# A change to a kernel

A Trainium2 kernel in Tile. Each change is traced through the code before it is run; then its result is given, and at the end why.

## The inputs

From the reference program:

~~~python
D_MODEL = 1024
BATCH = 1
SEQ = 1024
DEPTH = 2
CHUNK = 64
RMS_EPS = 1e-6
M_HEADS = 4
M_HEAD_DIM = D_MODEL // 4
M_WIDTH = M_HEADS * M_HEAD_DIM
CONV_K = 4
P_GROUPS = 4
P_WINDOWS = (2, 4, 8, 16)
P_GROUP_DIM = D_MODEL // 4
P_WIDTH = P_GROUPS * P_GROUP_DIM
A_IN = 3 * M_WIDTH + 2 * M_HEADS + 2 * P_WIDTH
A_OUT_IN = M_WIDTH + P_WIDTH
C_HEADS = 8
QK_NOPE = 128
QK_ROPE = 64
QK_HEAD = QK_NOPE + QK_ROPE
V_HEAD = 128
Q_LORA = 384
KV_LORA = 256
C_WIDTH = C_HEADS * V_HEAD
C_IN = Q_LORA + KV_LORA + QK_ROPE + C_WIDTH
ROPE_THETA = 10000.0
Q_BLOCK = 128
N_A = (DEPTH + 1) // 2
N_C = DEPTH // 2
kernel_name = 'hybrid_mlstm_pool_mla_stream'
_drawn_inputs = setup_inputs
def setup_inputs(seed: int = 0) -> dict:
    key = jax.random.key(seed)
    ks = list(jax.random.split(key, 32))
    f32 = jnp.float32
    def normal(shape, scale):
        return jax.random.normal(ks.pop(), shape, f32) * scale
    def gain(shape):
        return 1.0 + normal(shape, 0.02)
    x = normal((BATCH, SEQ, D_MODEL), 1.0)
    offsets = jax.random.randint(ks.pop(), (BATCH, 1), 0, 64) * CHUNK
    positions = (offsets + jnp.arange(SEQ)[None, :]).astype(jnp.int32)
    a_b_if = jnp.concatenate([normal((N_A, M_HEADS), 0.1),
                              jnp.linspace(3.0, 6.0, M_HEADS)[None, :] + normal((N_A, M_HEADS), 0.1)], axis=-1)
    return {
        'x': x,
        'positions': positions,
        'a_norm_g': gain((N_A, D_MODEL)),
        'a_w_in': normal((N_A, D_MODEL, A_IN), D_MODEL ** -0.5),
        'a_b_if': a_b_if,
        'a_conv_w': normal((N_A, CONV_K, M_WIDTH), CONV_K ** -0.5),
        'a_conv_b': normal((N_A, M_WIDTH), 0.02),
        'a_w_q': normal((N_A, M_HEADS, M_HEAD_DIM, M_HEAD_DIM), M_HEAD_DIM ** -0.5),
        'a_w_k': normal((N_A, M_HEADS, M_HEAD_DIM, M_HEAD_DIM), M_HEAD_DIM ** -0.5),
        'a_w_v': normal((N_A, M_HEADS, M_HEAD_DIM, M_HEAD_DIM), M_HEAD_DIM ** -0.5),
        'a_head_norm_g': gain((N_A, M_WIDTH)),
        'a_skip': gain((N_A, M_WIDTH)),
        'a_pool_w': normal((N_A, P_GROUPS, P_GROUP_DIM, P_GROUP_DIM), P_GROUP_DIM ** -0.5),
        'a_pool_scale': 1.0 + normal((N_A, P_WIDTH), 0.1),
        'a_w_out': normal((N_A, A_OUT_IN, D_MODEL), A_OUT_IN ** -0.5),
        'c_norm_g': gain((N_C, D_MODEL)),
        'c_w_in': normal((N_C, D_MODEL, C_IN), D_MODEL ** -0.5),
        'c_q_norm_g': gain((N_C, Q_LORA)),
        'c_kv_norm_g': gain((N_C, KV_LORA)),
        'c_w_uq': normal((N_C, Q_LORA, C_HEADS * QK_HEAD), Q_LORA ** -0.5),
        'c_w_ukv': normal((N_C, KV_LORA, C_HEADS * (QK_NOPE + V_HEAD)), KV_LORA ** -0.5),
        'c_qn_g': gain((N_C, QK_HEAD)),
        'c_kn_g': gain((N_C, QK_HEAD)),
        'c_w_out': normal((N_C, C_WIDTH, D_MODEL), C_WIDTH ** -0.5),
    }
def setup_inputs(seed=0):
    import zlib
    import numpy as np
    out = dict(_drawn_inputs(seed))
    spreads = {}
    factors = {'a_norm_g': 3.109,
     'a_conv_b': 4.9,
     'a_head_norm_g': 8.0,
     'a_skip': 8.0,
     'c_norm_g': 8.0,
     'c_q_norm_g': 8.0,
     'c_kv_norm_g': 8.0,
     'c_qn_g': 8.0,
     'c_kn_g': 8.0}
    for name, (base, spread) in spreads.items():
        noise = np.random.default_rng([zlib.crc32(name.encode()), seed]).standard_normal(out[name].shape)
        drawn = base * np.exp(spread * noise) if base else spread * noise
        out[name] = __import__('jax').numpy.asarray(drawn.astype(out[name].dtype))
    for name, factor in factors.items():
        out[name] = (out[name] * factor).astype(out[name].dtype)
    return out
~~~

## The kernel

This version passes the check below. Parts that the changes do not touch are left out, as marked.

~~~python
import numpy as np
from contextlib import ExitStack
import concourse.bacc as bacc
import concourse.bass as bass
import concourse.tile as tile
from concourse import mybir
from concourse.bass_utils import run_bass_kernel_spmd
from concourse.masks import make_identity
F32 = mybir.dt.float32
F32R = mybir.dt.float32r
I32 = mybir.dt.int32
AF = mybir.ActivationFunctionType
ALU = mybir.AluOpType
PSUM = bass.MemoryType.PSUM
DRAM = bass.MemoryType.DRAM
AX = mybir.AxisListType
P = 128
S = 1024
D = 1024
NT = S // P
KD = D // P
HALF = 512
EPS = 1e-6
M_HEADS = 4
HD = 256
WINDOWS = (2, 4, 8, 16)
C_HEADS = 8
NOPE = 128
ROPE = 64
QKH = NOPE + ROPE
QL = 384
KVL = 256
QL_T = QL // P
KVL_T = KVL // P
A_XM, A_OM, A_GATE, A_ZM, A_XP, A_ZP = 0, 1024, 2048, 2056, 3080, 4104
C_CQ, C_CKV, C_KPE, C_Z = 0, QL, QL + KVL, QL + KVL + ROPE
# ... lines 37 to 43 stand in the diff
TRI = (0, 512, 896, 1152, 1280)
def _parts(value, bits, n):
    from fractions import Fraction
    out = []
    rest = value
    top = 0
    while Fraction(2) ** (top + 1) <= rest:
        top += 1
    lsb = top - bits + 1
    for _ in range(n):
        unit = Fraction(2) ** lsb
        q = int(rest / unit)
        out.append(float(q * unit))
        rest -= q * unit
        lsb -= bits
    return out
def _two_pi():
    from fractions import Fraction
    digits = "6.28318530717958647692528676655900576839433879875021164194988918461563281"
    whole, frac = digits.split(".")
    return Fraction(int(whole + frac), 10 ** len(frac))
def hybrid(tc, ins, consts, out, dbg=None):
    nc = tc.nc
    ctx = ExitStack()
    with ctx:
        _hybrid(ctx, tc, nc, ins, consts, out, dbg)
def _hybrid(ctx, tc, nc, ins, consts, out, dbg):
    V, A, G, T, SY = nc.vector, nc.scalar, nc.gpsimd, nc.tensor, nc.sync
    x_in = ins["x"][0]
    out_d = out[0]
    def pool(name, bufs=1, **kw):
        return tc.tile_pool(name=name, bufs=bufs, reuse_waits="tile", **kw)
    cp = ctx.enter_context(tc.tile_pool(name="const", bufs=1))
    dp = ctx.enter_context(tc.tile_pool(name="dram", bufs=1, space=DRAM))
    pmm = ctx.enter_context(tc.tile_pool(name="pmm", bufs=5, space=PSUM))
    ptr = ctx.enter_context(tc.tile_pool(name="ptr", bufs=3, space=PSUM))
    y_d = dp.tile([2 * D, S], F32, name="y_d")
    x1_d = dp.tile([S, D], F32, name="x1_d")
    rr_d = dp.tile([M_HEADS, 2, TRI[4]], F32, name="rr_d")
    z_d = dp.tile([D, S], F32, name="z_d")
    oz_d = dp.tile([D, S], F32, name="oz_d")
    rk_d = dp.tile([C_HEADS, S], F32, name="rk_d")
    ident = cp.tile([P, P], F32, name="ident")
    make_identity(nc, ident)
    identr = cp.tile([P, P], F32R, name="identr")
    V.tensor_copy(identr[:], ident[:])
# ... lines 90 to 92 left out
    pieces = []
    def add_rows(name, ap, n):
        nonlocal at
        pieces.append((at, n, ap))
        col[name] = at
        at += n
    add_rows("conv_w", ins["a_conv_w"][0].rearrange("c (k p) -> (c k) p", p=P), 32)
    add_rows("conv_b", ins["a_conv_b"].rearrange("o (k p) -> (o k) p", p=P), 8)
    add_rows("head_g", ins["a_head_norm_g"].rearrange("o (k p) -> (o k) p", p=P), 8)
    add_rows("skip", ins["a_skip"].rearrange("o (k p) -> (o k) p", p=P), 8)
    add_rows("pool_s", ins["a_pool_scale"].rearrange("o (k p) -> (o k) p", p=P), 8)
    add_rows("c_norm_g", ins["c_norm_g"].rearrange("o (k p) -> (o k) p", p=P), 8)
    add_rows("q_norm_g", ins["c_q_norm_g"].rearrange("o (k p) -> (o k) p", p=P), QL_T)
    add_rows("kv_norm_g", ins["c_kv_norm_g"].rearrange("o (k p) -> (o k) p", p=P), KVL_T)
    add_rows("qn_g", ins["c_qn_g"][:, 0:NOPE], 1)
    add_rows("kn_g", ins["c_kn_g"][:, 0:NOPE], 1)
    cols = cp.tile([P, P], F32, name="cols")
    def load_columns():
        G.memset(rows[:], 0.0)
        for r0, n, ap in pieces:
            SY.dma_start(rows[r0:r0 + n, :], ap)
# ... lines 114 to 116 left out
    def gcol(name, i=0):
        c = col[name] + i
        return cols[:, c:c + 1]
    def split(hi, lo, src, hi_eng="pool"):
        if hi_eng == "pool":
            i = G.tensor_scalar(hi, src, 1.0, 1.0, ALU.mult, ALU.mult)
        elif hi_eng == "act":
            i = A.copy(hi, src)
        else:
            i = V.tensor_copy(hi, src)
        return i, V.tensor_tensor(lo, src, hi.bitcast(F32), ALU.subtract)
    def split_scaled(hi, lo, src, scale):
        A.activation(hi, src, AF.Copy if isinstance(scale, float) else AF.Identity, scale=scale)
        V.scalar_tensor_tensor(lo, src, scale, hi.bitcast(F32), ALU.mult, ALU.subtract)
    def split_psum(hi, lo, src):
        A.copy(hi, src)
        V.tensor_tensor(lo, src, hi.bitcast(F32), ALU.subtract)
    def mm3(acc, terms, start=True, stop=True):
        n = len(terms)
        for i, ((lh, ll), (rh, rl)) in enumerate(terms):
            T.matmul(acc, lh, rh, start=start and i == 0, stop=False)
            T.matmul(acc, lh, rl, start=False, stop=False)
            T.matmul(acc, ll, rh, start=False, stop=stop and i == n - 1)
    wpool = {}
    def wload(shape, src, hi_eng="pool", own=None, into=None):
        n = int(np.prod(shape[1:]))
        queue = wpool.get("queue", SY)
        wp, WN, nst, nsp = wpool["now"] if own is None else own
        sp_, nst = wpool.get("stage", (wp, nst)) if own is None else (wp, nst)
        st = sp_.tile([P, WN], F32, name="w_st", tag="w_st", bufs=nst)
        if into is not None:
            flat = "p k n -> p (k n)"
            queue.dma_start(st[:, :n].rearrange("p (k n) -> p k n", n=shape[2]), src)
            split(into[0][:].rearrange(flat), into[1][:].rearrange(flat), st[:, :n], hi_eng)
            return into
        hi = wp.tile([P, WN], F32R, name="w_hi", tag="w_hi", bufs=nsp)
        lo = wp.tile([P, WN], F32R, name="w_lo", tag="w_lo", bufs=nsp)
        if len(shape) == 3:
            sv = st[:, :n].rearrange("p (k n) -> p k n", n=shape[2])
            hv = hi[:, :n].rearrange("p (k n) -> p k n", n=shape[2])
            lv = lo[:, :n].rearrange("p (k n) -> p k n", n=shape[2])
        else:
            sv, hv, lv = st[:, :n], hi[:, :n], lo[:, :n]
        queue.dma_start(sv, src)
        insts = split(hi[:, :n], lo[:, :n], st[:, :n], hi_eng)
        if wpool.pop("behind", None):
            for i in insts:
                tc.keep_in_program_order(i)
        return hv, lv
    def rstd_of(dst, ssq, n):
        V.tensor_scalar(dst, ssq, 1.0 / n, EPS, ALU.mult, ALU.add)
        shape = list(dst.shape)
        G.tensor_tensor(dst, dst, mhalf[:shape[0], 0:1].to_broadcast(shape), ALU.pow)
# ... lines 170 to 188 left out
    def om_weights(h):
        width = HD + (8 if h == M_HEADS - 1 else 0)
        c0 = A_OM + h * HD
        res = []
        for kk in range(2):
            wh, wl = wload([P, 4, width], w_in[kk * 512:(kk + 1) * 512, c0:c0 + width].rearrange("(k p) n -> p k n", p=P))
# ... lines 195 to 199 left out
        ps = pmm.tile([P, 512], F32, name="om_ps", tag="mm")
# ... lines 201 to 207 left out
    with pool("xload") as tp:
# ... lines 209 to 217 left out
        ws = om_weights(M_HEADS - 1)
# ... lines 219 to 226 left out
        def x_norm(j):
            xt = xts[j]
            rs = tp.tile([P, 1], F32, name="x_rs", tag="x_rs", bufs=4)
            sq = tp.tile([P, D], F32, name="x_sq", tag="x_sq", bufs=1)
# ... lines 231 to 233 left out
        def x_turn(j):
            xt = xts[j]
            js = slice(j * P, (j + 1) * P)
# ... lines 237 to 255 left out
    def feat_pieces(c0, use, w=None):
        wh, wl = w or feat_w(c0)
        for half in range(2):
# ... lines 259 to 263 left out
    def run(gen, n=10 ** 6):
        for _ in range(n):
            if next(gen, gen) is gen:
                return
# ... lines 268 to 324 left out
        for half in range(2):
# ... lines 326 to 331 left out
    def zm_pieces(h, xcs, ws=(None, None)):
# ... lines 333 to 363 left out
        ps = ptr.tile([P, 512], F32, name="g_ps", tag="tr")
# ... lines 365 to 429 left out
    class Chunk:
# ... lines 431 to 440 left out
        def v(self, xhl, wv):
            xh, xl = xhl
            vh = hb.tile([P, 4, HD + 2], F32R, name="vh", tag="vh", bufs=1)
            vl = hb.tile([P, 4, HD + 2], F32R, name="vl", tag="vl", bufs=1)
            V.tensor_copy(vh[:, :, HD:HD + 2], vones[:].unsqueeze(1).broadcast_to([P, 4, 2]))
            V.tensor_copy(vl[:, :, HD:HD + 2], vzero[:].unsqueeze(1).broadcast_to([P, 4, 2]))
            for jj in range(2):
                ps = pmm.tile([P, 512], F32, name="v_ps", tag="mm")
                for j2 in range(2):
                    js = slice((2 * jj + j2) * P, (2 * jj + j2 + 1) * P)
                    mm3(ps[:, j2 * HD:(j2 + 1) * HD],
                        [((xh[:, k, js], xl[:, k, js]), (wv[0][:, k, :], wv[1][:, k, :])) for k in range(2)])
                pv = ps[:].rearrange("p (j d) -> p j d", d=HD)
                split_psum(vh[:, 2 * jj:2 * jj + 2, 0:HD], vl[:, 2 * jj:2 * jj + 2, 0:HD], pv)
            self.vh, self.vl = vh, vl
        def kq(self, chl, wk, wq):
            ch, cl = chl
# ... lines 458 to 475 left out
        def decay(self):
            h, c, rb = self.h, self.c, self.rb
            for i in range(4):
                tr = slice(TRI[i], TRI[i + 1])
# ... lines 480 to 482 left out
        def scores(self):
# ... lines 484 to 486 left out
            for i in range(4):
                n = HALF - i * P
                ks = slice(i * P, (i + 1) * P)
                tr = slice(TRI[i], TRI[i + 1])
# ... lines 491 to 494 left out
        def update(self):
            h, kf, vh, vl = self.h, self.kf, self.vh, self.vl
# ... lines 497 to 515 left out
        def outputs(self, sig):
            h, c, sh, sl_, vh, vl, qh, ql = self.h, self.c, self.sh, self.sl, self.vh, self.vl, self.qh, self.ql
            self.hs = hs = hb.tile([P, 4, HD], F32, name="hs", tag="hs", bufs=1)
            ssq = hb.tile([P, 4], F32, name="h_ssq", tag="h_ssq", bufs=2)
            for j in range(4):
# ... lines 521 to 528 left out
                if self.state is not None:
                    sth, stl = self.state
                    pi = pmm.tile([P, 512], F32, name="i_ps", tag="mm")
                    js = slice(j * P, (j + 1) * P)
# ... lines 533 to 542 left out
                sq = hb.tile([P, HD], F32, name="h_sq", tag="h_sq", bufs=1)
# ... lines 544 to 560 left out
    for h in reversed(range(M_HEADS)):
# ... lines 562 to 573 left out
        else:
            sig = new_sig()
            ws = om_weights(h)
# ... lines 577 to 618 left out
    w_out = ins["a_w_out"][0]
    octx = ExitStack()
# ... lines 621 to 637 left out
    wo = [load_wo(0, 0)]
# ... lines 639 to 649 left out
    def norm_stats(tp, srcs):
        ssq = tp.tile([P, 4], F32, name="nt_ssq", tag="nt_ssq", bufs=2)
        for j, xt in enumerate(srcs):
            sq = tp.tile([P, D], F32, name="nt_sq", tag="nt_sq", bufs=1)
# ... lines 654 to 658 left out
    def norm_turn(srcs, gname, hi_of, lo_of):
        for k in range(KD):
# ... lines 661 to 663 left out
            split_scaled(hi_of(k), lo_of(k), ps[:], gcol(gname, k))
    halves = []
    def x1_turn(half):
        hs_ = slice(half * HALF, (half + 1) * HALF)
        norm_turn([t[:] for t in halves[half]], "c_norm_g", lambda k: x1h[:, k, hs_], lambda k: x1l[:, k, hs_])
    for half in range(2):
        if half == 1:
            sctx.close()
            del wpool["stage"]
            x1p = x1n_ctx.enter_context(pool("x1n"))
            x1h = x1p.tile([P, KD, S], F32R, name="x1h")
            x1l = x1p.tile([P, KD, S], F32R, name="x1l")
        x1t = []
        halves.append(x1t)
        for ch in range(2):
            cs = slice(ch * HALF, (ch + 1) * HALF)
            pss = []
            for j in range(4):
                ps = pmm.tile([P, 512], F32, name="o_ps", tag="mm")
                pss.append(ps)
            for n in range(8):
# ... lines 685 to 687 left out
                wh, wl = wo.pop(0) if wo else load_wo(n, ch)
                if ch == 0 and n >= 4:
                    j = 4 * half + n - 4
                    xt = op.tile([P, D], F32, name="x1t", tag="x1t", bufs=8)
                    SY.dma_start(xt[:], x_in[j * P:(j + 1) * P, :])
                    x1t.append(xt)
                for j in range(4):
                    js = slice(j * P, (j + 1) * P)
                    mm3(pss[j][:], [((yh[:, k, js], yl[:, k, js]), (wh[:, k, :], wl[:, k, :])) for k in range(2)],
                        start=n == 0, stop=n == 7)
                if half == 0 and ch == 1:
                    load_y(1, n)
            for j in range(4):
                V.tensor_tensor(x1t[j][:, cs], pss[j][:], x1t[j][:, cs], ALU.add)
            if half == 1 and ch == 0:
                x1_turn(0)
        for j in range(4):
            rowsl = slice((4 * half + j) * P, (4 * half + j + 1) * P)
            SY.dma_start(x1_d[rowsl, :], x1t[j][:])
            if dbg and "x1" in dbg:
                SY.dma_start(dbg["x1"][rowsl, :], x1t[j][:])
        norm_stats(op, [t[:] for t in x1t])
    yctx.close()
    w_c = ins["c_w_in"][0]
    CW = C_Z // 2
    cctx = ExitStack()
    cin = cctx.enter_context(pool("cin"))
    u = cin.tile([P, NT, C_Z], F32, name="u", bufs=1)
    def u_weights(c0):
        ws = []
        for k0 in range(0, KD, 3):
            kn = min(3, KD - k0)
            wh, wl = wload([P, kn, CW], w_c[k0 * P:(k0 + kn) * P, c0:c0 + CW].rearrange("(k p) n -> p k n", p=P))
            ws += [(wh[:, k, :], wl[:, k, :]) for k in range(kn)]
        return ws
    def u_tiles(c0, ws, js):
        for j in js:
            sl = slice(j * P, (j + 1) * P)
            ps = pmm.tile([P, 512], F32, name="u_ps", tag="mm")
            mm3(ps[:, 0:CW], [((x1h[:, k, sl], x1l[:, k, sl]), ws[k]) for k in range(KD)])
            A.copy(u[:, j, c0:c0 + CW], ps[:, 0:CW])
    ws = u_weights(0)
    u_tiles(0, ws, range(0, 4))
    x1_turn(1)
    octx.close()
    lc = ctx.enter_context(pool("lc", side="right"))
    cqh = lc.tile([P, QL_T, S], F32R, name="cqh")
    cql = lc.tile([P, QL_T, S], F32R, name="cql")
    ckh = lc.tile([P, KVL_T, S], F32R, name="ckh")
    ckl = lc.tile([P, KVL_T, S], F32R, name="ckl")
    kroh = lc.tile([P, S], F32R, name="kroh")
    krol = lc.tile([P, S], F32R, name="krol")
    sskpe = lc.tile([P, NT], F32, name="sskpe")
    cgq = lc.tile([P, NT, ROPE], F32, name="cgq")
    sgq = lc.tile([P, NT, ROPE], F32, name="sgq")
    RH = ROPE // 2
    def rope(rp, src, cg, sg, n, eng):
        shape = [P, n, ROPE]
        ra = rp.tile(shape, F32, name="rope_a", tag=f"rope_a{n}", bufs=1 if n == NT else 2)
        rb = rp.tile(shape, F32, name="rope_b", tag=f"rope_b{n}", bufs=1 if n == NT else 2)
        eng.tensor_tensor(ra[:], src, cg, ALU.mult)
        eng.tensor_tensor(rb[:], src, sg, ALU.mult)
        eng.tensor_tensor(ra[:, :, 0:RH], ra[:, :, 0:RH], rb[:, :, RH:ROPE], ALU.subtract)
        eng.tensor_tensor(ra[:, :, RH:ROPE], ra[:, :, RH:ROPE], rb[:, :, 0:RH], ALU.add)
        return ra
    def rope_tables(rp, cgk, sgk):
        posi = rp.tile([NT, P], I32, name="posi")
        SY.dma_start(posi[:], ins["positions"].rearrange("o (j p) -> (o j) p", p=P))
        posf = rp.tile([NT, P], F32, name="posf")
        V.tensor_copy(posf[:], posi[:])
        pp = ptr.tile([P, 512], F32, name="pos_ps", tag="tr")
        T.transpose(pp[:, 0:NT], posf[:], ident[0:NT, 0:NT])
# ... lines 760 to 762 left out
        SY.dma_start(freq[:], consts["inv_freq"].to_broadcast([P, RH]))
        gains = rp.tile([P, 2, ROPE], F32, name="gains")
        SY.dma_start(gains[:, 0, :], ins["c_qn_g"][:, NOPE:QKH].to_broadcast([P, ROPE]))
        SY.dma_start(gains[:, 1, :], ins["c_kn_g"][:, NOPE:QKH].to_broadcast([P, ROPE]))
        sh3 = [P, NT, RH]
        ang = rp.tile(sh3, F32, name="ang")
        V.tensor_tensor(ang[:], post[:].unsqueeze(2).broadcast_to(sh3), freq[:].unsqueeze(1).broadcast_to(sh3), ALU.mult)
# ... lines 770 to 776 left out
        V.tensor_scalar(k1[:], ang[:], float(1 / (4096 * two_pi)), magic, ALU.mult, ALU.add)
        V.tensor_scalar(k1[:], k1[:], magic, None, ALU.subtract)
        def sub(k, part):
            V.scalar_tensor_tensor(r[:], k[:], -part, r[:], ALU.mult, ALU.add)
        V.scalar_tensor_tensor(r[:], k1[:], -big[0], ang[:], ALU.mult, ALU.add)
        sub(k1, big[1])
        sub(k1, big[2])
        V.tensor_scalar(k2[:], r[:], float(1 / two_pi), magic, ALU.mult, ALU.add)
# ... lines 785 to 789 left out
        V.tensor_scalar(k2[:], r[:], pi32, float(-two_pi), ALU.is_gt, ALU.mult)
        V.tensor_tensor(k1[:], r[:], k2[:], ALU.add)
        V.tensor_scalar(k2[:], r[:], -pi32, float(two_pi), ALU.is_lt, ALU.mult)
        V.tensor_tensor(r[:], k1[:], k2[:], ALU.add)
# ... lines 794 to 796 left out
        A.activation(sn[:], r[:], AF.Sin)
        V.scalar_tensor_tensor(cn[:], r[:], -1.0, r[:], ALU.mult, ALU.max)
        V.tensor_scalar(cn[:], cn[:], -1.0, float(np.float32(np.pi / 2)), ALU.mult, ALU.add)
        A.activation(cn[:], cn[:], AF.Sin)
        for w, cg, sg in ((0, cgq, sgq), (1, cgk, sgk)):
            for part in range(2):
                cs = slice(part * RH, (part + 1) * RH)
                gv = gains[:, w, cs].unsqueeze(1).broadcast_to(sh3)
                G.tensor_tensor(cg[:, :, cs], cn[:], gv, ALU.mult)
                G.tensor_tensor(sg[:, :, cs], sn[:], gv, ALU.mult)
    cgk = cin.tile([P, NT, ROPE], F32, name="cgk", bufs=1)
    sgk = cin.tile([P, NT, ROPE], F32, name="sgk", bufs=1)
    def c_stats(half):
        for c0, n in ((C_CQ, QL), (C_CKV, KVL)):
            ssq = cin.tile([P, 4], F32, name="c_ssq", tag="c_ssq", bufs=2)
            for j in range(4):
                sq = cin.tile([P, QL], F32, name="c_sq", tag="c_sq", bufs=1)
                A.activation(sq[:, 0:n], u[:, 4 * half + j, c0:c0 + n], AF.Square, accum_out=ssq[:, j:j + 1])
            rs = cin.tile([P, 4], F32, name="c_rs", tag="c_rs", bufs=2)
            rstd_of(rs[:], ssq[:], n)
            for j in range(4):
                uv = u[:, 4 * half + j, c0:c0 + n]
                V.tensor_scalar(uv, uv, rs[:, j:j + 1], None, ALU.mult)
    def c_turn(half):
        hs_ = slice(half * HALF, (half + 1) * HALF)
        for c0, n, gname, dh, dl in ((C_CQ, QL, "q_norm_g", cqh, cql), (C_CKV, KVL, "kv_norm_g", ckh, ckl)):
            for k in range(n // P):
                ps = ptr.tile([P, 512], F32, name="c_ps", tag="tr")
                for j in range(4):
                    T.transpose(ps[:, j * P:(j + 1) * P], u[:, 4 * half + j, c0 + k * P:c0 + (k + 1) * P], ident[:])
                split_scaled(dh[:, k, hs_], dl[:, k, hs_], ps[:], gcol(gname, k))
    def z_block(h):
        wh, wl = wload([P, KD, P], w_c[:, C_Z + h * P:C_Z + (h + 1) * P].rearrange("(k p) n -> p k n", p=P))
        for half in range(2):
            hs_ = slice(half * HALF, (half + 1) * HALF)
            ps = pmm.tile([P, 512], F32, name="z_ps", tag="mm")
            mm3(ps[:], [((wh[:, k, :], wl[:, k, :]), (x1h[:, k, hs_], x1l[:, k, hs_])) for k in range(KD)])
            zt = x1p.tile([P, HALF], F32, name="zt", tag="zt", bufs=3)
            A.activation(zt[:], ps[:], AF.Silu)
            SY.dma_start(z_d[h * P:(h + 1) * P, hs_], zt[:])
    u_tiles(0, ws, range(4, NT))
    with pool("rope") as rp:
        rope_tables(rp, cgk, sgk)
    ws = u_weights(CW)
    u_tiles(CW, ws, range(0, 4))
    c_stats(0)
    u_tiles(CW, ws, range(4, NT))
# ... lines 844 to 847 left out
    for j in range(NT):
        sq = cin.tile([P, ROPE], F32, name="kpe_sq", tag="kpe_sq", bufs=2)
        A.activation(sq[:], kpe[:, j, :], AF.Square, accum_out=sskpe[:, j:j + 1])
    kr = rope(cin, kpe, cgk[:], sgk[:], NT, G)
    krh = cin.tile([P, NT, 2, ROPE], F32R, name="krh", bufs=1)
    krl = cin.tile([P, NT, 2, ROPE], F32R, name="krl", bufs=1)
    for i in range(2):
        V.tensor_copy(krh[:, :, i, :], kr[:])
        V.tensor_tensor(krl[:, :, i, :], kr[:], krh[:, :, i, :].bitcast(F32), ALU.subtract)
    z_block(1)
    c_turn(1)
    z_block(2)
    for src, dst in ((krh, kroh), (krl, krol)):
        for half in range(2):
            ps = ptr.tile([P, 512], F32R, name="kr_ps", tag="tr")
            for j in range(4):
# ... lines 864 to 879 stand in the diff
            rq = ap_.tile([P, 2, NT], F32, name="rq", tag="rq", bufs=2)
            for hh in range(2):
                qnh = ap_.tile([P, S], F32R, name="qnh", tag="qnh", bufs=3)
                qnl = ap_.tile([P, S], F32R, name="qnl", tag="qnl", bufs=3)
                qro = ap_.tile([P, S], F32R, name="qro", tag="qro", bufs=3)
                res.append((qnh, qnl, qro, rq[:, hh, :]))
            for half in range(2):
                raws, ros = [], []
                for j in range(4 * half, 4 * half + 4):
                    js = slice(j * P, (j + 1) * P)
                    ps = pmm.tile([P, 512], F32, name="q_ps2", tag="mm")
                    mm3(ps[:, 0:2 * QKH], [((cqh[:, k, js], cql[:, k, js]), (wh[:, k, :], wl[:, k, :])) for k in range(QL_T)])
                    raw = ap_.tile([P, 2, QKH], F32, name="q_raw", tag="q_raw", bufs=4)
                    A.copy(raw[:].rearrange("p h d -> p (h d)"), ps[:, 0:2 * QKH])
                    for hh in range(2):
                        sq = ap_.tile([P, QKH], F32, name="q_sq", tag="q_sq", bufs=1)
                        A.activation(sq[:], raw[:, hh, :], AF.Square, accum_out=ssq[:, hh, j:j + 1])
                    sh3 = [P, 2, ROPE]
                    rr = rope(ap_, raw[:, :, NOPE:QKH], cgq[:, j, :].unsqueeze(1).broadcast_to(sh3),
                              sgq[:, j, :].unsqueeze(1).broadcast_to(sh3), 2, G)
                    ro = ap_.tile([P, 2, 2, ROPE], F32R, name="q_ro", tag="q_ro", bufs=4)
                    split(ro[:, :, 0, :], ro[:, :, 1, :], rr[:])
                    raws.append(raw)
                    ros.append(ro)
                    yield
                hs_ = slice(half * HALF, (half + 1) * HALF)
                for hh in range(2):
                    qnh, qnl, qro, _ = res[hh]
                    ps = ptr.tile([P, 512], F32, name="qT_ps", tag="tr")
                    for j in range(4):
                        T.transpose(ps[:, j * P:(j + 1) * P], raws[j][:, hh, 0:NOPE], ident[:])
                    split_scaled(qnh[:, hs_], qnl[:, hs_], ps[:], gcol("qn_g"))
                yield
                for hh in range(2):
                    qnh, qnl, qro, _ = res[hh]
                    ps = ptr.tile([P, 512], F32R, name="qr_ps", tag="tr")
# ... lines 916 to 966 stand in the diff
            sps = {}
            def scores(jt):
                js = slice(jt * P, (jt + 1) * P)
                n = (jt + 1) * P
                cut = n if n <= HALF else ((jt + 2) // 2) * P
                chunks = [(0, cut)] + ([(cut, n)] if cut < n else [])
                sp = ap_.tile([P, S], F32, name="sp", tag="sp", bufs=SP_BUFS)
                mx = ap_.tile([P, 4], F32, name="mx", tag="mx", bufs=6)
                for b, (c0, c1) in enumerate(chunks):
                    ps = pmm.tile([P, 512], F32, name="s2_ps", tag="mm")
                    cs = slice(c0, c1)
                    w = c1 - c0
                    for i, (l, r_) in enumerate(((qnh, knh), (qnh, knl), (qnl, knh), (qro, kroh), (qro, krol))):
                        T.matmul(ps[:, 0:w], l[:, js], r_[:, cs], start=i == 0, stop=i == 4)
                    if c1 == n:
                        V.memset(ps[0:64, w - 64:w], -1.0e34)
                    V.tensor_tensor_reduce(sp[:, cs], ps[:, 0:w], rkb[:, cs], 1.0,
                                           -3.0e38 if b == 0 else mx[:, b - 1:b], ALU.mult, ALU.max, mx[:, b:b + 1])
                nb = len(chunks)
                V.tensor_scalar(mx[:, 2:3], mx[:, nb - 1:nb], rq[:, jt:jt + 1], -1.0, ALU.mult, ALU.mult)
                A.activation(sp[:, 0:n], sp[:, 0:n], AF.Exp, bias=mx[:, 2:3], scale=rq[:, jt:jt + 1], accum_out=mx[:, 3:4])
                V.reciprocal(mx[:, 3:4], mx[:, 3:4])
                V.tensor_scalar(sp[:, 0:n], sp[:, 0:n], mx[:, 3:4], None, ALU.mult)
                sps[jt] = sp
            pts = {}
            def turn(jt):
                grp, jj = divmod(jt, 2)
                sp = sps.pop(jt)
                for blk in range(jt // 4 + 1):
                    if jj == 0:
                        pth = ap_.tile([P, 4, 2, P], F32R, name="pth", tag="pth", bufs=PT_BUFS)
                        ptl = ap_.tile([P, 4, 2, P], F32R, name="ptl", tag="ptl", bufs=PT_BUFS)
                        pts[jt // 2, blk] = (pth, ptl)
                    pth, ptl = pts[jt // 2, blk]
                    nbk = min(4, jt + 1 - 4 * blk)
                    ps = ptr.tile([P, 512], F32, name="pT_ps", tag="tr")
                    for i in range(nbk):
                        T.transpose(ps[:, i * P:(i + 1) * P], sp[:, (4 * blk + i) * P:(4 * blk + i + 1) * P], ident[:])
                    pv = ps[:, 0:nbk * P].rearrange("p (i t) -> p i t", t=P)
                    split_psum(pth[:, 0:nbk, jj, :], ptl[:, 0:nbk, jj, :], pv)
            def values(jt):
                grp = jt // 2
                ts_ = slice(grp * 2 * P, (grp + 1) * 2 * P)
                zt = ap_.tile([P, 2 * P], F32, name="z2", tag="z2", bufs=3)
                SY.dma_start(zt[:], z_d[h * P:(h + 1) * P, ts_])
                po = pmm.tile([P, 512], F32, name="po", tag="mm")
                for i in range(jt + 1):
                    pth, ptl = pts[grp, i // 4]
                    lo_ = 0 if i < jt else 1
                    ph = pth[:, i % 4, lo_:2, :].rearrange("p a t -> p (a t)")
                    pl = ptl[:, i % 4, lo_:2, :].rearrange("p a t -> p (a t)")
                    mm3(po[:, lo_ * P:2 * P], [((vh[:, i, :], vl[:, i, :]), (ph, pl))], start=i == 0, stop=i == jt)
                V.tensor_tensor(zt[:], po[:, 0:2 * P], zt[:], ALU.mult)
                SY.dma_start(oz_d[h * P:(h + 1) * P, ts_], zt[:])
            return scores, turn, values
        later, after = [], []
        def turn_next():
            turn_, values_, j = later.pop(0)
            turn_(j)
            if after:
# ... lines 1027 to 1046 stand in the diff
                scores(jt)
                later.append((turn, values, jt))
                while done < pieces * (jt + 1) // NT:
                    next(fill, None)
                    done += 1
                if len(later) > LOOK:
                    turn_next()
            for _ in fill:
                pass
        while later:
            turn_next()
        if after:
            after.pop()()
    w_out = ins["c_w_out"][0]
    with ExitStack() as octx:
        wpool["now"] = (octx.enter_context(pool("weights_o")), D, 2, KD)
        op = octx.enter_context(pool("cout"))
        oh = op.tile([P, KD, S], F32R, name="oh", bufs=1)
        ol = op.tile([P, KD, S], F32R, name="ol", bufs=1)
        ws = []
        for k in range(KD):
            ws.append(wload([P, D], w_out[k * P:(k + 1) * P, :]))
        for k in range(KD):
            os_ = op.tile([P, S], F32, name="os", bufs=2)
            SY.dma_start(os_[:], oz_d[k * P:(k + 1) * P, :])
            split(oh[:, k, :], ol[:, k, :], os_[:])
        for j in range(NT):
            js = slice(j * P, (j + 1) * P)
            xr = op.tile([P, D], F32, name="x1r", bufs=2)
            SY.dma_start(xr[:], x1_d[js, :])
            for ch in range(2):
                cs = slice(ch * HALF, (ch + 1) * HALF)
                ps = pmm.tile([P, 512], F32, name="f_ps", tag="mm")
                mm3(ps[:], [((oh[:, k, js], ol[:, k, js]), (ws[k][0][:, cs], ws[k][1][:, cs])) for k in range(KD)])
                V.tensor_tensor(xr[:, cs], ps[:], xr[:, cs], ALU.add)
                SY.dma_start(out_d[js, cs], xr[:, cs])
_INS = ['x', 'positions', 'a_norm_g', 'a_w_in', 'a_b_if', 'a_conv_w', 'a_conv_b', 'a_w_q', 'a_w_k', 'a_w_v',
        'a_head_norm_g', 'a_skip', 'a_pool_w', 'a_pool_scale', 'a_w_out', 'c_norm_g', 'c_w_in', 'c_q_norm_g',
        'c_kv_norm_g', 'c_w_uq', 'c_w_ukv', 'c_qn_g', 'c_kn_g', 'c_w_out']
TC_KW = dict(schedule_with_timeline_sim=True)
def _consts():
    inv_freq = (10000.0 ** (-np.arange(0, ROPE, 2, dtype=np.float64) / ROPE)).astype(np.float32)
    corr = np.ones((4, 16), np.float32)
    for g, w in enumerate(WINDOWS):
        for t in range(w - 1):
            corr[g, t] = w / (t + 1.0)
    return {"inv_freq": inv_freq[None, :], "pool_corr": corr.reshape(1, 64)}
def kernel(**inputs):
    nc = bacc.Bacc("TRN2", target_bir_lowering=False, num_devices=1)
    arrays, ins, consts = {}, {}, {}
    for name in _INS:
        a = np.ascontiguousarray(inputs[name])
        arrays[f"in_{name}_dram"] = a
        ins[name] = nc.dram_tensor(f"in_{name}_dram", a.shape, mybir.dt.from_np(a.dtype), kind="ExternalInput").ap()
    for name, a in _consts().items():
        arrays[f"const_{name}_dram"] = a
        consts[name] = nc.dram_tensor(f"const_{name}_dram", a.shape, mybir.dt.from_np(a.dtype), kind="ExternalInput").ap()
    out = nc.dram_tensor("out_0_dram", (1, S, D), F32, kind="ExternalOutput").ap()
    with tile.TileContext(nc, **TC_KW) as tc:
        hybrid(tc, ins, consts, out)
    r = run_bass_kernel_spmd(nc, [arrays], core_ids=[0])
    return r.results[0]["out_0_dram"]
~~~

## The check

Each version is built for the chip and then run in the instruction-level simulator with its race detector on. The run must end, and the outputs must be finite and agree with the reference within bounds. A version can fail by a data race, a semaphore race, a deadlock, NaN or inf, wrong values, a read of memory that it has not written, or a refusal by the build. The simulator fills memory that was never written with NaN and refuses most reads of bytes that still belong to an earlier tile. Tile gives a tile its slot at its first write; tiles of one tag take their slots in the order in which the code first writes them, while other ready work may be reordered; a deadlock over slots is found when the kernel is built. The race detector takes semaphore waits and drains, with what follows from them, as order. Queue order serves between TensorE's matmuls and transposes, except in the row-tile case below; on another engine it does not order a compute instruction's write after an earlier compute instruction's read, whatever the distance. It also counts as data races, when nothing orders them, two engines on one PSUM bank and 32-partition quadrant, reads included; two matmuls from different row tiles of one tiling mode into one bank and quadrant; and two Pool instructions in which different Q7 cores both read or both write the same 16 partitions, the cores being counted from each operand's start partition. A wait on an engine's compute instruction covers its earlier compute instructions. Most reads of SBUF or PSUM bytes last written under another tensor's name are refused, padding included.

## Change 1, to the kernel above

~~~diff
--- before.py
+++ after.py
@@ -37,7 +37,6 @@
 PT_BUFS = 3
 SP_BUFS = 4
 LOOK = 2
-RKB = 1
 STAGE = 8
 EARLY = 3
 PAD = 15
@@ -864,16 +863,64 @@
                 T.transpose(ps[:, j * P:(j + 1) * P], src[:, 4 * half + j, :, :].rearrange("p a b -> p (a b)"), identr[:])
             A.copy(dst[:, half * HALF:(half + 1) * HALF], ps[:].bitcast(F32))
     cctx.close()
+    kctx = ExitStack()
+    wkv_own = (kctx.enter_context(pool("weights_kv", side="right")), KVL_T * 2 * P, 1, 1)
+    kvp = kctx.enter_context(pool("attn_kv", side="right"))
+    w_ukv = ins["c_w_ukv"][0]
+    def kv_head(h, res):
+        wh, wl = wload([P, KVL_T, 2 * P], w_ukv[:, h * 2 * P:(h + 1) * 2 * P].rearrange("(k p) n -> p k n", p=P), own=wkv_own)
+        knh = kvp.tile([P, S], F32R, name="knh", tag="knh", bufs=2)
+        knl = kvp.tile([P, S], F32R, name="knl", tag="knl", bufs=2)
+        vh = kvp.tile([P, NT, P], F32R, name="vh2", tag="vh2", bufs=2)
+        vl = kvp.tile([P, NT, P], F32R, name="vl2", tag="vl2", bufs=2)
+        rkb = kvp.tile([P, S], F32, name="rkb", tag="rkb", bufs=1)
+        res += [knh, knl, vh, vl, rkb]
+        ssq = kvp.tile([P, NT], F32, name="k_ssq", tag="k_ssq", bufs=2)
+        raws = []
+        for jj in range(4):
+            j0 = 2 * jj
+            ps = pmm.tile([P, 512], F32, name="kv_ps", tag="mm")
+            for j2 in range(2):
+                js = slice((j0 + j2) * P, (j0 + j2 + 1) * P)
+                mm3(ps[:, j2 * 2 * P:(j2 + 1) * 2 * P],
+                    [((ckh[:, k, js], ckl[:, k, js]), (wh[:, k, :], wl[:, k, :])) for k in range(KVL_T)])
+            pv = ps[:].rearrange("p (j a d) -> p j a d", a=2, d=P)
+            raw = kvp.tile([P, 2, P], F32, name="k_raw", tag="k_raw", bufs=4)
+            A.copy(raw[:], pv[:, :, 0, :])
+            split_psum(vh[:, j0:j0 + 2, :], vl[:, j0:j0 + 2, :], pv[:, :, 1, :])
+            for j2 in range(2):
+                sq = kvp.tile([P, P], F32, name="k_sq", tag="k_sq", bufs=1)
+                A.activation(sq[:], raw[:, j2, :], AF.Square, accum_out=ssq[:, j0 + j2:j0 + j2 + 1])
+            raws.append(raw)
+            yield
+        rk = kvp.tile([P, NT], F32, name="rk", tag="rk", bufs=2)
+        V.tensor_tensor(ssq[:], ssq[:], sskpe[:], ALU.add)
+        rstd_of(rk[:], ssq[:], QKH)
+        for half in range(2):
+            ps = ptr.tile([P, 512], F32, name="kT_ps2", tag="tr")
+            for j in range(4):
+                T.transpose(ps[:, j * P:(j + 1) * P], raws[2 * half + j // 2][:, j % 2, :], ident[:])
+            hs_ = slice(half * HALF, (half + 1) * HALF)
+            split_scaled(knh[:, hs_], knl[:, hs_], ps[:], gcol("kn_g"))
+            yield
+        ps = ptr.tile([P, 512], F32, name="rk_ps", tag="tr")
+        T.transpose(ps[0:NT, 0:P], rk[:], ident[:])
+        rkr = kvp.tile([NT, P], F32, name="rkr", tag="rkr", bufs=1)
+        V.tensor_copy(rkr[:], ps[0:NT, 0:P])
+        SY.dma_start(rk_d[h, :].rearrange("(j p) -> j p", p=P), rkr[:])
+        SY.dma_start(rkb[:], rk_d[h:h + 1, :].to_broadcast([P, S]))
+    qs, kvs = {}, {}
+    kv0 = kv_head(0, kvs.setdefault(0, []))
     for h in range(3, C_HEADS):
         z_block(h)
+        run(kv0, 1 if h < 5 else 2)
+    run(kv0)
     x1n_ctx.close()
     wctx.close()
-    with ExitStack() as kctx:
+    with kctx:
         wq_own = (kctx.enter_context(pool("weights_q")), QL_T * 2 * QKH, 1, 1)
-        wkv_own = (kctx.enter_context(pool("weights_kv")), KVL_T * 2 * P, 1, 1)
         ap_ = kctx.enter_context(pool("attn"))
         w_uq = ins["c_w_uq"][0]
-        w_ukv = ins["c_w_ukv"][0]
         def q_pair(hp2, res):
             wh, wl = wload([P, QL_T, 2 * QKH], w_uq[:, hp2 * 2 * QKH:(hp2 + 1) * 2 * QKH].rearrange("(k p) n -> p k n", p=P), own=wq_own)
             ssq = ap_.tile([P, 2, NT], F32, name="q_ssq", tag="q_ssq", bufs=2)
@@ -916,51 +963,10 @@
                     for j in range(4):
                         T.transpose(ps[:, j * P:(j + 1) * P], ros[j][:, hh, :, :].rearrange("p a b -> p (a b)"), identr[:])
                     A.copy(qro[:, hs_], ps[:].bitcast(F32))
+                rh = rq[:, :, 4 * half:4 * half + 4]
+                rstd_of(rh, ssq[:, :, 4 * half:4 * half + 4], QKH)
+                V.tensor_scalar(rh, rh, QKH ** -0.5, None, ALU.mult)
                 yield
-            rstd_of(rq[:], ssq[:], QKH)
-            V.tensor_scalar(rq[:], rq[:], QKH ** -0.5, None, ALU.mult)
-        def kv_head(h, res):
-            wh, wl = wload([P, KVL_T, 2 * P], w_ukv[:, h * 2 * P:(h + 1) * 2 * P].rearrange("(k p) n -> p k n", p=P), own=wkv_own)
-            knh = ap_.tile([P, S], F32R, name="knh", tag="knh", bufs=2)
-            knl = ap_.tile([P, S], F32R, name="knl", tag="knl", bufs=2)
-            vh = ap_.tile([P, NT, P], F32R, name="vh2", tag="vh2", bufs=2)
-            vl = ap_.tile([P, NT, P], F32R, name="vl2", tag="vl2", bufs=2)
-            rkb = ap_.tile([P, S], F32, name="rkb", tag="rkb", bufs=RKB)
-            res += [knh, knl, vh, vl, rkb]
-            ssq = ap_.tile([P, NT], F32, name="k_ssq", tag="k_ssq", bufs=2)
-            raws = []
-            for jj in range(4):
-                j0 = 2 * jj
-                ps = pmm.tile([P, 512], F32, name="kv_ps", tag="mm")
-                for j2 in range(2):
-                    js = slice((j0 + j2) * P, (j0 + j2 + 1) * P)
-                    mm3(ps[:, j2 * 2 * P:(j2 + 1) * 2 * P],
-                        [((ckh[:, k, js], ckl[:, k, js]), (wh[:, k, :], wl[:, k, :])) for k in range(KVL_T)])
-                pv = ps[:].rearrange("p (j a d) -> p j a d", a=2, d=P)
-                raw = ap_.tile([P, 2, P], F32, name="k_raw", tag="k_raw", bufs=4)
-                A.copy(raw[:], pv[:, :, 0, :])
-                split_psum(vh[:, j0:j0 + 2, :], vl[:, j0:j0 + 2, :], pv[:, :, 1, :])
-                for j2 in range(2):
-                    sq = ap_.tile([P, P], F32, name="k_sq", tag="q_sq", bufs=1)
-                    A.activation(sq[:], raw[:, j2, :], AF.Square, accum_out=ssq[:, j0 + j2:j0 + j2 + 1])
-                raws.append(raw)
-                yield
-            rk = ap_.tile([P, NT], F32, name="rk", tag="rk", bufs=2)
-            V.tensor_tensor(ssq[:], ssq[:], sskpe[:], ALU.add)
-            rstd_of(rk[:], ssq[:], QKH)
-            for half in range(2):
-                ps = ptr.tile([P, 512], F32, name="kT_ps2", tag="tr")
-                for j in range(4):
-                    T.transpose(ps[:, j * P:(j + 1) * P], raws[2 * half + j // 2][:, j % 2, :], ident[:])
-                hs_ = slice(half * HALF, (half + 1) * HALF)
-                split_scaled(knh[:, hs_], knl[:, hs_], ps[:], gcol("kn_g"))
-            yield
-            ps = ptr.tile([P, 512], F32, name="rk_ps", tag="tr")
-            T.transpose(ps[0:NT, 0:P], rk[:], ident[:])
-            rkr = ap_.tile([NT, P], F32, name="rkr", tag="rkr", bufs=1)
-            V.tensor_copy(rkr[:], ps[0:NT, 0:P])
-            SY.dma_start(rk_d[h, :].rearrange("(j p) -> j p", p=P), rkr[:])
-            SY.dma_start(rkb[:], rk_d[h:h + 1, :].to_broadcast([P, S]))
         def attend(h, q, kv):
             qnh, qnl, qro, rq = q
             knh, knl, vh, vl, rkb = kv
@@ -1027,20 +1033,22 @@
                 after.pop()()
             if j % 2 == 1:
                 after.append(lambda: values_(j))
-        qs, kvs = {}, {}
+        kv1 = kv_head(1, kvs.setdefault(1, []))
+        q0 = q_pair(0, qs.setdefault(0, []))
         def ahead(h):
-            if h + 1 < C_HEADS:
+            if h == 0:
+                yield from q0
+                yield from kv1
+            elif h + 1 < C_HEADS:
                 yield from kv_head(h + 1, kvs.setdefault(h + 1, []))
                 yield
             if h % 2 == 1 and h + 1 < C_HEADS:
                 yield from q_pair((h + 1) // 2, qs.setdefault((h + 1) // 2, []))
-        for _ in q_pair(0, qs.setdefault(0, [])):
-            pass
-        for _ in kv_head(0, kvs.setdefault(0, [])):
-            pass
+        run(kv1, 4)
+        run(q0, 6)
         for h in range(C_HEADS):
             fill = ahead(h)
-            pieces = 7 if h % 2 == 0 else 19
+            pieces = 10 if h == 0 else 8 if h % 2 == 0 else 20
             done = 0
             scores, turn, values = attend(h, qs[h // 2][h % 2], kvs[h])
             for jt in range(NT):
~~~

### Trace

1. The diff, hunk by hunk.
 - Constants: `RKB = 1` goes.
 - `kv_head` moves before the `z_block` loop. Its tiles move from `attn` and the former `weights_kv` to the right-side pools `weights_kv` and `attn_kv`. `k_sq` gets its own tag, `rkb` gets `bufs=1`, and the second `yield` group sits inside `for half`.
 - `kv0` is stepped between the calls of `z_block(3..7)`.
 - `with kctx:` replaces the fresh ExitStack, and the `weights_kv` pool and `w_ukv` inside it go.
 - `q_pair`: the rstd of `rq` is taken per half, on `rq[:, :, 4*half:4*half+4]`, before the last `yield` of that half.
 - Driver: `kv1` and `q0` are created, `run(kv1, 4)` and `run(q0, 6)` are called, `ahead(0)` finishes both, and `pieces` becomes 10, 8 or 20.

2. `RKB`. Its one printed use was `bufs=RKB`, now `bufs=1`, which is the same value. Closed.

3. Early `kv_head(0)`. It reads `ckh`, `ckl` and `sskpe`, all in `lc`, opened on the context `ctx`, so they outlive `cctx.close()`. `c_turn(1)` and the `kpe_sq` loop come earlier in the code. `run(kv0, ...)` gives 1+1+2+2+2 = 8 nexts. The generator yields 4 times in the `jj` loop and 2 times in the half loop, so the seventh next ends it, and the later calls get the default. Head 0 is complete before attention. `kvs[0]` holds five tiles from the first next on.

4. Pools. `kctx` is entered twice over, once by `enter_context` and later by `with kctx:`; an ExitStack permits that and closes at the end of the block. `weights_kv` and `attn_kv` lie on the right, above `lc`, and close after `attn`. For space, `attn_kv` holds 4 tags x 2 x 4 KiB, 4 KiB of `rkb`, 4 KiB of `k_raw`, and about 1 KiB of small tiles. `weights_kv` holds 3 x 2 KiB. That is about 47 KiB while `x1n` (64 KiB plus 6 KiB of `zt`) and `lc` (about 52 KiB) are alive, some 169 KiB. The constant pool and the open weights pool behind `wctx` are set up partly in left-out lines, so the total cannot be formed. The Trainium skill's SBUF page gives about 208 KiB usable; nothing printed exceeds it.

5. PSUM and operands. `kv_ps` stays on tag `mm` and the transposes on tag `tr`. Engines are unchanged in `kv_head`. The new `rstd_of(rh, ...)` is called with `rh` of shape [P, 2, 4]. `rstd_of` does `mhalf[:shape[0], 0:1].to_broadcast(shape)` with a 3-D shape; the former call passed `rq[:]`, [P, 2, 8], also 3-D. All operands are SBUF, legal for VectorE and Pool. Each half writes disjoint columns, and its `ssq` columns are written by that half's four `Square` activations. Closed.

6. `rkb` with one slot. Head 1's `rkb` write must come after all of head 0's `scores`, which read the old one, or program order would ask for the slot while reads still to come hold it. For `h == 0`, the fill consists of 6 remaining steps of `q0`, then `kv1`. `run(kv1, 4)` took the four `jj` pieces, so 2 yields remain and a ninth next runs the `rkb` tail. After jt = 6, `10 * 7 // 8 = 8` nexts are done; the ninth comes after `scores(7)`. Closed for head 0. For even h, 8 pieces: kv yields 6, `ahead` yields a seventh after the tail. After jt = 5, `8*6//8 = 6`; after jt = 6, 7 nexts are done, and the seventh next runs the tail with the `rkb` write before `scores(7)`.

7. That last count needs a check against the passing code. Formerly kv yielded 5 and `pieces` was 7: after jt = 6, `7*7//8 = 6`, and the sixth next ran the tail before `scores(7)` too. So in both versions the new `rkb` tile's write precedes the last read of the old one in code order. With one slot, the DMA into the new tile must wait for a release that depends on `scores(7)`. The sync queue also carries `z2` and `oz_d` transfers, but `scores(7)` itself waits for none issued after that DMA: it reads `q`, `kn`, `kro` and the old `rkb`, and takes `sp`, whose slot is freed by `turn`. `turn` splits through PSUM and needs no later DMA. No cycle shows. The suspicion closes on those operands.

8. `q0` split in two. Does `scores` ever read the second half of `q` before the code writes it? One half yields once per `j` (4), once after the `qT_ps` splits, and once after `A.copy(qro[:, hs_], ...)` and the `rq` lines: 6 steps. `run(q0, 6)` completes half 0: `qnh`, `qnl`, `qro` columns 0:512 and `rq` columns 0:4. The first four trips, jt = 0..3, read `js` up to 512 and `rq[:, 3:4]`: all written.

9. The trips by hand, `h = 0`, `pieces = 10`, fill run after `scores(jt)` by `while done < pieces * (jt + 1) // NT`. jt = 0: 10//8 = 1, `q0` step 7 (j = 4). jt = 1: 20//8 = 2, step 8. jt = 2: 30//8 = 3, step 9. jt = 3: 40//8 = 5, steps 10 (j = 7) and 11, the `qT` step, which writes `qnh` and `qnl` columns 512:1024. Step 12, the `qr` step, has not run.

10. Next is `scores(4)`, `js = 512:640`. It issues `T.matmul(ps[:, 0:w], l[:, js], ...)` with `l = qro`, whose columns 512:1024 only step 12 writes. It then reads `rq[:, 4:5]` in `V.tensor_scalar(mx[:, 2:3], ...)` and in the `Exp` activation's scale, also written only in step 12. Step 12 comes after `scores(4)`, since jt = 4 gives 50//8 = 6.

11. Could anything else put step 12 earlier? `yield from q0` adds no step and loses none; `turn_next` runs only `turn` and `values`. `ahead(0)` reaches `q0` on its first next. Could Tile reorder the write in front? In code order the read comes first, so the tracked dependency is write-after-read, which holds the copy behind the matmul. These are first-use tiles: pair 0 takes the first two of three `qro` slots and the first `rq` slot, so no earlier pair wrote them. The bytes are either never written or last written under another tensor's name by a closed pool. This one does not close.

12. Remaining places. Later pairs are complete before their first head, because `for _ in fill` drains the odd head's generator. `kvs[1]` is drained likewise at the end of head 0.

13. Weighing: the space total is open but unshown. The read of `qro[:, 512:640]` ahead of its writer is certain on every schedule. Values never written would become NaN downstream, but the read itself is met first, most likely as a refused read of stale or unwritten bytes. The forecast is a failure by reading unwritten memory.

Verdict before the run: it reads memory that it has not written, or goes out of bounds (chance of passing: 4 in 100).

### Result

The version read memory that it had not written, or went out of bounds.

~~~text
RuntimeError: Attempt to read data for sbuf tensor qro_8715 (id: 944) accessed memory that's potentially conflicting with
  - x1h_6623 (line 673, 
~~~

## Trying a fix

Steps 9 to 11 found it. The refused read is of `qro_8715`, whose unwritten columns still belong to `x1h_6623` of line 673; the message is cut after that. Six fill steps must precede `scores(4)`; `pieces` for head 0 alone sets this and keeps the interleaving.

~~~diff
--- before.py
+++ after.py
@@ -1049,5 +1049,5 @@
         for h in range(C_HEADS):
             fill = ahead(h)
-            pieces = 10 if h == 0 else 8 if h % 2 == 0 else 20
+            pieces = 12 if h == 0 else 8 if h % 2 == 0 else 20
             done = 0
             scores, turn, values = attend(h, qs[h // 2][h % 2], kvs[h])
~~~

After jt = 3 the fill has taken 12 * 4 // 8 = 6 steps, so all of `q0` is written before `scores(4)`. The ninth step, with head 1's `rkb`, now comes before `scores(6)`. Odd heads of the passing kernel wrote theirs before `scores(3)` with one slot too, so a slot deadlock is unlikely. Later pairs are drained before use. What remains is a fault that the refused read hid. Chance of passing: 88 in 100.

The patched version passed the check.

The run confirms that six advances before `scores(4)` suffice, and that head 1's early `rkb` write brings no slot deadlock; the patched version was not run on a chip. The patch cures the fault and keeps the change, giving up only some later spacing of head 0's fill. The text of the try says "`pieces` for head 0 alone sets this"; the count in `run(q0, 6)` sets it too.

## Why change 1 failed

The rule comes from the check: most reads of SBUF or PSUM bytes last written under another tensor's name are refused. Tile can order a read behind its writer only where the code issues the writer first.

In the kernel before the change, `for _ in q_pair(0, ...)` drained both halves before the loop. By the code, a chip would be harmed too, using leftover data of the closed pool `x1n` as query values (not run).

The trace in hindsight. Steps 9 to 11 decided it, and they hold. Two counts are false. Step 5 gives "four `Square` activations" to each half; each of its four `j` runs one for each of the two heads, so there are eight. Step 3: "1+1+2+2+2 = 8 nexts": `run` returns when the seventh next finds the generator exhausted, so the loop makes 7, and the closing `run(kv0)` makes the eighth. Step 4 says that `kctx` is "entered twice over"; `enter_context` enters the pools, and `kctx` itself is entered once, by `with kctx:`. Step 6 says that head 1's `rkb` write "must come after all of head 0's `scores`"; in the code it need not, since Tile can hold that write until the old tile's last read. Step 7 tested the early `rkb` write for even heads only; in odd heads the tail already precedes `scores(3)`. The patched version keeps that pacing for the heads after 0, and the failing version, with `rkb` in a single slot, was built and reached the simulator, so no deadlock over slots was found there. The patched version moves head 1's `rkb` write ahead of `scores(6)` and passed as well. The space total in step 4 rested on left-out lines; the build reached the simulator, so it fits.

To carry over. When a generator that was drained before a loop is advanced inside it instead, count its yields against the pacing formula at each trip, and check that the piece writing a column block runs before the first trip that reads it.
